# A change to a kernel

A Trainium2 kernel in raw Bass. Each change is traced through the code before it is run; then its result is given, and at the end why.

## The inputs

From the reference program:

~~~python
D_MODEL = 1024
BATCH = 1
SEQ = 512
DEPTH = 1
CHUNK = 64
EPS = 1e-6
GMLP_BLOCK = 128
GMLP_GROUPS = 4
GMLP_GROUP_DIM = 128
GMLP_WIDTH = GMLP_GROUPS * GMLP_GROUP_DIM
HG_HEADS = 8
HG_DK = 128
HG_DV = D_MODEL // HG_HEADS
HG_WIDTH = HG_HEADS * HG_DK
HG_VWIDTH = HG_HEADS * HG_DV
N_BRANCH = 2
D_FF = 4 * D_MODEL
IN_SPLITS = (GMLP_WIDTH, GMLP_WIDTH, HG_WIDTH, HG_WIDTH, HG_VWIDTH, HG_VWIDTH, D_MODEL, D_MODEL)
IN_COLS = sum(IN_SPLITS)
DEPTH_2 = 2
N_EVEN = (DEPTH_2 + 1) // 2
N_ODD = DEPTH_2 // 2
D_FF_2 = 2816
N_MOD = 9
ATT_HEADS = 4
ATT_QK_DIM = 64
ATT_V_DIM = 2 * ATT_QK_DIM
QK_COLS = ATT_HEADS * 2 * ATT_QK_DIM
ATT_WIDTH = ATT_HEADS * ATT_V_DIM
Q_BLOCK = 128
POOL_WINDOWS = (2, 4, 8, 16)
POOL_GROUPS = len(POOL_WINDOWS)
POOL_WIDTH = D_MODEL // 2
POOL_GROUP_DIM = POOL_WIDTH // POOL_GROUPS
AB_IN_WIDTH = 2 * QK_COLS + ATT_WIDTH + POOL_WIDTH
MIX_WIDTH = ATT_WIDTH + POOL_WIDTH
CONV_WIDTH = D_MODEL
CONV_K = 3
_drawn_inputs = setup_inputs
def setup_inputs(seed=0):
    out = dict(first_inputs(seed))
    for name, value in second_inputs(seed + 1).items():
        if name != "x":
            out[name + "_2"] = value
    return out
def setup_inputs(seed=0):
    import zlib
    import numpy as np
    out = dict(_drawn_inputs(seed))
    spreads = {}
    factors = {'gmlp_ln_g': 2.988,
     'gmlp_ln_b': 7.623,
     'hg_norm_g': 2.676,
     'qk_norm_g_2': 8.0,
     'lambda_q1_2': 64.0,
     'lambda_k1_2': 200.0,
     'lambda_q2_2': 4.299,
     'lambda_k2_2': 2.82,
     'subln_g_2': 2.913}
    for name, (base, spread) in spreads.items():
        noise = np.random.default_rng([zlib.crc32(name.encode()), seed]).standard_normal(out[name].shape)
        drawn = base * np.exp(spread * noise) if base else spread * noise
        out[name] = __import__('jax').numpy.asarray(drawn.astype(out[name].dtype))
    for name, factor in factors.items():
        out[name] = (out[name] * factor).astype(out[name].dtype)
    return out
~~~

## The kernel

This version passes the check below. Parts that the changes do not touch are left out, as marked.

~~~python
from contextlib import ExitStack
import concourse.bass as bass
from concourse import mybir
F32 = mybir.dt.float32
F32R = mybir.dt.float32r
I32 = mybir.dt.int32
U8 = mybir.dt.uint8
ALU = mybir.AluOpType
ACT = mybir.ActivationFunctionType
AX = mybir.AxisListType
ds = bass.ds
P = 128
EPS = 1e-6
class Steps:
    def __init__(self, sem, names, reps=1, base=0):
        self.sem, self.names, self.base, self.per = sem, list(names), base, len(names)
        assert len(set(self.names)) == self.per
        self.end = base + reps * self.per
        self.place = {n: k for k, n in enumerate(self.names)}
        self.cursor = 0
    def one(self, name):
        assert self.names[self.cursor % self.per] == name, (name, self.names[self.cursor % self.per])
        self.cursor += 1
        return 1
    def after(self, name, i=0):
        k = self.base + self.place[name] + 1
        return k + i * self.per if isinstance(i, int) else i * self.per + k
    def before(self, i=0):
        return self.base + i * self.per if isinstance(i, int) else i * self.per + self.base
# ... lines 30 to 37 left out
):
    _, S, D = x.shape
    DK = D // P
    NT = S // P
    PAN = 2 * P
    UNIT = DK * PAN
    GW = gmlp_ln_g.shape[1]
# ... lines 45 to 47 left out
    PAIRS = D // PAN
# ... lines 49 to 70 left out
    U_FFN = {}
# ... lines 72 to 91 left out
    n_seven = 0
# ... lines 93 to 97 left out
    with ctx:
# ... lines 99 to 107 left out
        def sem(name):
            return ctx.enter_context(nc.semaphore(name))
# ... lines 110 to 123 left out
        ev = sb("ev", [P, 2, 2 * S], F32)
# ... lines 125 to 189 left out
        gu = ar("gu", [P, GW // P, S], F32, 48)
# ... lines 191 to 215 left out
        QT = S // 2
        t_hi = ar("t_hi", [P, 3, 4, QT], F32R, 0)
        t_lo = ar("t_lo", [P, 3, 4, QT], F32R, 12)
        t_raw = ar("t_raw", [P, 3, 4, QT], F32, 12)
        x_hi = ar("x_hi", [P, 3, UNIT // 2], F32R, 24)
        x_lo = ar("x_lo", [P, 3, UNIT // 2], F32R, 36)
# ... lines 222 to 230 stand in the diff
            return in_ring(batch, w_lo, x_lo)
        def raw_block(s, n, k):
            return w_raw[:, s, :].rearrange("p (k n) -> p k n", n=PAN)[:, 4 * k:4 * k + 4, n * P:(n + 1) * P]
        def batch_raw(batch):
# ... lines 235 to 238 left out
            return w_raw[:, (batch - 4) % 2, (batch - 4) // 2 * (UNIT // 2):((batch - 4) // 2 + 1) * (UNIT // 2)]
# ... lines 240 to 243 left out
        def first_bank(s):
            return po[:, s, 0, 0:QT]
        def third_bank(s):
            return pm[:, 2 * s, 0:QT]
        def other_bank(s):
            return po[:, s, 1, 0:QT]
# ... lines 250 to 254 left out
        hi_done = sem("weight_hi_act")
        lo_done = sem("weight_lo_dve")
        chunk_done = sem("chunk_done")
# ... lines 258 to 279 left out
        s_mods = sem("mods")
        s_win = sem("windows_pool")
# ... lines 282 to 288 stand in the diff
        pre_pe = Steps(s_pre_pe, [f"x{j}{half}" for half in "ab" for j in range(QUADS)] + ["vec", "b0", "b1"])
        pre_dve = Steps(s_pre_dve, ["zero"] + [f"x{j}{half}" for half in "ab" for j in range(QUADS)]
# ... lines 291 to 340 left out
        hg_dve = Steps(s_h_dve, lv_names + ["kd0", "kd1", f"cp{LV}", f"cp{LAST}", "QQ0", "QQ1", "QQ2", "KD", "sql", "y1", "y2", "yl"],
                       reps=PAIRS, base=1)
# ... lines 343 to 348 left out
        mix_act = Steps(s_m_act, ["mh"], reps=PAIRS)
        mix_dve = Steps(s_m_dve, ["m", "ml"], reps=PAIRS, base=1)
        ff_act = Steps(s_f_act, [f"hi{v}" for v in range(4)], reps=FFG)
        ff_dve = Steps(s_f_dve, [f"{n}{v}" for v in range(4) for n in ("hid", "lo")], reps=FFG, base=1)
        ada = Steps(s_ada, [f"a{k}" for k in range(DK)], reps=2 * FFG)
        asum = Steps(s_asum, ["tr", "rd"], reps=2 * FFG)
        mod_pe = Steps(s_mod_pe, ["mod"], reps=2 * FFG)
        mod_dve = Steps(s_mod, ["mod"], reps=2 * FFG)
# ... lines 357 to 360 left out
        for l in range(2):
            for j in range(2):
                for g, n in enumerate(GROUPS):
# ... lines 364 to 372 stand in the diff
        t_dve = Steps(s_t_dve, ["step", "r1", "r3", "r2", "r4", "lo2", "lo3", "lo4", "lo1"], reps=len(SEVEN))
        t_act = Steps(s_t_act, ["hi2", "hi3", "hi4", "hi1"], reps=len(SEVEN))
# ... lines 375 to 427 left out
        cv_act = Steps(s_c_act, ["hi"], reps=PAIRS)
# ... lines 429 to 446 left out
        def taken(eng, un, banks=2):
# ... lines 448 to 540 left out
        def _(pool):
# ... lines 542 to 566 left out
            for o in range(2 * FFG * DK):
                l, g, k = o // (FFG * DK), o // DK % FFG, o % DK
                if o == 0:
                    pool.wait_ge(chunk_done, 2 * U_OUT)
# ... lines 571 to 599 left out
        def _(pe):
            def product(slot, un, kc, hi, lo, wait_k=None, ks=None, between=None):
# ... lines 602 to 608 left out
                for k, b in order:
# ... lines 610 to 622 left out
                    if k == ks[-1]:
                        mm.then_inc(chunk_done, 1)
            def product_tokens(slot, un, wait_k=None, between=None):
# ... lines 626 to 628 left out
                for t in range(NT):
# ... lines 630 to 641 left out
                    if t % 2 == 1:
                        mm.then_inc(chunk_done, 1)
            def last_gain(name):
                return sum_gain[:, :] if name == "00" else ones[:, :]
            def product_tail(slot, un, kc, hi, lo, name, wait_k=None):
                pe.wait_ge(lo_done, 2 * un + 1)
                pe.wait_ge(out_taken[slot], un + 2 - slot)
                for b, cols_ in ((0, slice(0, S)), (1, H[0]), (1, H[1])):
# ... lines 650 to 668 left out
                    else:
                        mm.then_inc(chunk_done, 1)
                pe.wait_ge(norm_dve[name].sem, norm_dve[name].after("add6b"))
                pe.matmul(pm[:, 1, H[1]], ones[:, :], ssq[:, H[1]], start=True, stop=False)
            def first_products(un, name):
# ... lines 674 to 690 left out
                def low_rows(ks):
                    for k in ks:
                        pe.wait_ge(norm_dve[name].sem, norm_dve[name].after(f"lo{k}"))
                        for b in range(2):
# ... lines 695 to 697 left out
                            if k == DK - 1:
                                mm.then_inc(chunk_done, 1)
# ... lines 700 to 724 left out
                for b in range(2):
# ... lines 726 to 728 left out
                    mm.then_inc(chunk_done, 1)
# ... lines 730 to 756 left out
            def sixteenth(slot, un, tokens, j):
# ... lines 758 to 777 left out
                if j % 8 == 7:
                    mm.then_inc(chunk_done, 1)
# ... lines 780 to 784 left out
            def pair(p, tokens):
                u0 = p * 4 + (U_HG + 4)
                def ahead(j0, j1):
                    for j in range(j0, j1):
                        m = j // 16
                        sixteenth(m % 2, u0 + m, m in tokens, j % 16)
# ... lines 791 to 883 left out
            def hidden_group(g, first=False, last=False):
# ... lines 885 to 889 left out
                for v in range(3 if last else 4):
                    product(v % 2, u0 + 4 + v, DK, b_hi, b_lo,
                            (lambda k: pe.wait_ge(s_f_dve, ff_dve.after(f"lo{k // 2}", g))) if v == 0 else None)
# ... lines 893 to 905 left out
            def last_down(u0, kc, wait_k):
# ... lines 907 to 920 left out
                for b, cols_ in ((0, slice(0, S)), (1, H[0]), (1, H[1])):
# ... lines 922 to 934 left out
                    else:
                        mm.then_inc(chunk_done, 1)
# ... lines 937 to 941 left out
            def block_product(o, batch, place, hi, lo, start=False):
                wh, wl = ring_hi(batch), ring_lo(batch)
                for k in range(4):
                    if batch <= 3:
                        c = slice(place * 4 * P + k * P, place * 4 * P + (k + 1) * P)
                    else:
                        c = slice(k * PAN + place * P, k * PAN + (place + 1) * P)
                    pe.matmul(o, wh[:, c], hi[:, k, :], start=(start and k == 0), stop=False, skip_group_check=True)
                    pe.matmul(o, wh[:, c], lo[:, k, :], start=False, stop=False, skip_group_check=True)
# ... lines 951 to 957 left out
            def seven_products(l, j, g, i):
                ug = U_FFN[l, j, g] + 2 * i
                w = SEVEN_FIRST[l, j, g] + i
# ... lines 961 to 986 stand in the diff
                    pe.wait_ge(s_t_dve, t_dve.after("lo1", e))
                block_product(other_bank(0), 4, 1, *t1, start=True)
                pe.wait_ge(s_y_dve, y_dve.after("c11u", w))
                block_product(first_bank(1), 3, 1, *t2).then_inc(s_y_pe, y_pe.one("p6u"))
                pe.wait_ge(s_y_act, y_act.after("u2g", w))
# ... lines 992 to 998 stand in the diff
                pe.wait_ge(s_y_act, y_act.after("u2u", w))
                block_product(first_bank(1), 5, 0, *t3).then_inc(s_y_pe, y_pe.one("p7u"))
                pe.wait_ge(lo_done, 2 * ug + 2)
                pe.wait_ge(s_y_act, y_act.after("u3g", w))
                if opening:
                    pe.wait_ge(s_t_dve, t_dve.after("lo4", e))
                block_product(first_bank(0), 6, 1, *t4).then_inc(s_y_pe, y_pe.one("p4g"))
                pe.wait_ge(s_y_dve, y_dve.after("c22g", w))
                block_product(other_bank(0), 6, 0, *b22).then_inc(chunk_done, 2)
                pe.wait_ge(lo_done, 2 * ug + 4)
# ... lines 1009 to 1011 left out
                block_product(other_bank(1), 7, 0, *b22).then_inc(chunk_done, 2)
            def ffn(l, j):
                name = f"{l}{2 * j}"
                then = {(0, 0): "01", (0, 1): "10", (1, 0): "11"}.get((l, j))
                for g, n in enumerate(GROUPS):
# ... lines 1017 to 1031 left out
                    wait_k = lambda k: pe.wait_ge(s_w_dve, ffn_dve[l, j, g].after("lo", k // 2))
# ... lines 1033 to 1088 left out
            def heads_step(un, j):
# ... lines 1090 to 1099 left out
                if k == DK - 1:
                    mm.then_inc(chunk_done, 1)
            def values_step(un, j):
# ... lines 1103 to 1114 left out
                if j % 8 == 7:
                    mm.then_inc(chunk_done, 1)
            OUT_ORDER = [4, 5, 6, 7, 0, 1, 2, 3]
            def mixed_step(j):
# ... lines 1119 to 1130 left out
                if j >= 14:
                    mm.then_inc(chunk_done, 1)
# ... lines 1133 to 1171 left out
            def next_mixed(ks):
                for k in ks:
# ... lines 1174 to 1180 left out
                    if k == 3:
                        mm.then_inc(chunk_done, 1)
# ... lines 1183 to 1268 left out
            mm.then_inc(chunk_done, 1)
# ... lines 1270 to 1276 left out
            down(U_CO, DK, lambda k: pe.wait_ge(s_c_dve, cv_dve.after(f"lo{k // 2}0")), "12")
            ffn(1, 1)
        @block.scalar
        def _(act):
            def done(un):
                act.wait_ge(chunk_done, at(un, 2, 2))
            def weight_hi(un, halves=(0, 1), s=0):
                for h in halves:
                    part = slice(h * UNIT // 2, (h + 1) * UNIT // 2)
                    if h == 0:
                        act.wait_ge(raw_landed[s], at(un - s, 8, 16))
                        if not (isinstance(un, int) and un < 2):
                            act.wait_ge(chunk_done, at(un, 2, -2))
# ... lines 1290 to 1458 left out
            def output_gate_step(p, step):
# ... lines 1460 to 1463 left out
                elif step == "lo":
                    act.wait_ge(s_h_act, hg_act.after("eo", p))
                    act.activation(flat(stats[:, :, :]), flat(stats[:, :, :]), ACT.Ln, bias=one_col[:, :])\
                        .then_inc(s_h_act, hg_act.one("lo"))
                else:
                    act.wait_ge(s_h_act, hg_act.after("lo", p))
                    act.activation(flat(stats[:, :, :]), flat(stats[:, :, :]), ACT.Exp, scale=-1.0)\
                        .then_inc(s_h_act, hg_act.one("ro"))
            def gelu_staged():
# ... lines 1473 to 1482 left out
                act.activation(flat(gu[:, 0:2, :]), ev[:, 0, :], ACT.Gelu).then_inc(s_g_act, gm_act.one("gu0"))
            def pair(p, more):
# ... lines 1485 to 1522 left out
                for h in range(2):
                    for j in range(NT - 1):
                        for i in range(j + 1, NT):
# ... lines 1526 to 1528 left out
                            if i == j + 1:
                                ins = act.activation(dst, src, ACT.Exp)
                            else:
# ... lines 1532 to 1536 left out
                                ins = act.activation(dst, src, ACT.Exp, bias=between)
                            ins.then_inc(s_h_act, hg_act.one(f"x{h}{j}{i}"))
# ... lines 1539 to 1587 left out
            act.activation(flat(gu[:, 2:4, :]), flat(sq[:, :, :]), ACT.Gelu).then_inc(s_g_act, gm_act.one("gu1"))
# ... lines 1589 to 1620 left out
            def hidden_group(g, last=False):
                for k in range(DK):
# ... lines 1623 to 1632 left out
                    elif not last:
# ... lines 1634 to 1637 left out
            def block_hi(batch, l, j, g, i):
                ug = U_FFN[l, j, g] + 2 * i
                w = SEVEN_FIRST[l, j, g] + i
                head = i == seven_from(l, j, g)
# ... lines 1642 to 1657 stand in the diff
                e = SEVEN.index((l, j))
                shift = norm_cols(f"{l}{2 * j}")[1]
                act.wait_ge(s_t_dve, t_dve.after("r4", e))
                for k in range(4):
                    ins = act.activation(t_hi[:, 0, k, :], t_raw[:, 0, k, :], ACT.Identity, bias=shift[:, 4 + k:5 + k])
                ins.then_inc(s_t_act, t_act.one("hi2"))
                for k in range(4):
                    ins = act.activation(t_hi[:, 1, k, :], t_raw[:, 1, k, :], ACT.Identity, bias=small[:, 40 + k:41 + k])
                ins.then_inc(s_t_act, t_act.one("hi3"))
                act.activation(t_hi[:, 2], t_raw[:, 2], ACT.Copy).then_inc(s_t_act, t_act.one("hi4"))
            def first_sum_hi(l, j):
                act.wait_ge(chunk_done, 2 * (U_FFN[l, j, 0] + 2 * PLAIN_PAIRS))
# ... lines 1670 to 1673 left out
            def seven_taken(l, j, g, i):
                un = U_FFN[l, j, g] + 2 * i
                w = SEVEN_FIRST[l, j, g] + i
                head = i == seven_from(l, j, g)
                more = i + 1 < GROUPS[g] // 2
                def ahead(batch):
                    if more:
                        block_hi(batch, l, j, g, i + 1)
                def kept(step, s, q, after):
                    act.wait_ge(s_y_pe, y_pe.after(after, w))
                    act.activation(ev[:, 1, q * QT:(q + 1) * QT], first_bank(s), ACT.Copy)\
                        .then_inc(s_y_act, y_act.one(step))
                if not head:
                    act.wait_ge(s_y_dve, y_dve.after("c12g", w - 1))
                kept("u1g", 0, 0, "p1g")
                if not head:
                    act.wait_ge(s_y_dve, y_dve.after("mul1", w - 1))
                    hidden_hi(l, j, g, i - 1)
                    act.wait_ge(s_y_dve, y_dve.after("c12u", w - 1))
                elif g == 0:
# ... lines 1694 to 1707 stand in the diff
                kept("u3u", 1, 3, "p7u")
                ahead(4)
                act.wait_ge(s_y_pe, y_pe.after("p4g", w))
                act.activation(ev[:, 0, 2 * QT:3 * QT], first_bank(0), ACT.Silu).then_inc(s_y_act, y_act.one("silu21"))
                ahead(5)
                ahead(6)
                if not more:
                    next_hi(un + 3, 1)
                act.wait_ge(s_y_dve, y_dve.after("c22g", w))
                act.activation(ev[:, 0, 3 * QT:4 * QT], ev[:, 0, 3 * QT:4 * QT], ACT.Silu)\
                    .then_inc(s_y_act, y_act.one("silu22"))
                ahead(7)
                act.wait_ge(s_y_dve, y_dve.after("c12g", w))
                act.activation(ev[:, 0, 0:2 * QT], ev[:, 0, 0:2 * QT], ACT.Silu).then_inc(s_y_act, y_act.one("silu1"))
                if not more:
                    act.wait_ge(s_y_dve, y_dve.after("mul1", w))
                    hidden_hi(l, j, g, i)
            def next_hi(un, s):
                act.wait_ge(raw_landed[s], 8 * (un - s) + 16)
                for h in range(2):
                    part = slice(h * UNIT // 2, (h + 1) * UNIT // 2)
                    act.activation(w_hi[:, s, part], w_raw[:, s, part], ACT.Copy).then_inc(hi_done, 1)
            def seven_group(l, j, g, n):
                for i in range(seven_from(l, j, g)):
                    un = U_FFN[l, j, g] + 2 * i
                    done(un)
                    if i == 0:
                        act.wait_ge(s_t_dve, t_dve.after("r4", SEVEN.index((l, j))))
                    act.activation(ev[:, 0, :], po[:, 0, :, :].rearrange("p b n -> p (b n)"), ACT.Silu)\
                        .then_inc(out_taken[0], 2)
                    if i + 1 < PLAIN_PAIRS:
# ... lines 1739 to 1741 left out
                        hidden_hi(l, j, g, i)
                        weight_hi(un + 3, (1,), s=1)
# ... lines 1744 to 1750 stand in the diff
                    seven_taken(l, j, g, i)
# ... lines 1752 to 1758 stand in the diff
                for g, n in enumerate(GROUPS):
                    if (l, j) in SEVEN:
# ... lines 1761 to 1950 left out
        def _(dve):
            def done(un):
                dve.wait_ge(chunk_done, at(un, 2, 2))
            def weight_lo(un, halves=(0, 1), s=0):
                for h in halves:
                    part = slice(h * UNIT // 2, (h + 1) * UNIT // 2)
                    dve.wait_ge(hi_done, at(un, 2, h + 1))
                    dve.tensor_tensor(w_lo[:, s, part], w_raw[:, s, part], w_hi[:, s, part].bitcast(F32),
                                      ALU.subtract).then_inc(lo_done, 1)
            def add_squares(name, chunks):
                na, nd = norm_act[name], norm_dve[name]
                for k in chunks:
# ... lines 1963 to 1965 left out
                    if name == "00" and k == 0:
                        ins = dve.tensor_scalar(ssq[:, :], sq[:, 0, :], square_gain[:, 0:1], None, ALU.mult)
                    elif name == "00":
                        ins = dve.scalar_tensor_tensor(ssq[:, :], sq[:, k % 2, :], square_gain[:, k:k + 1], ssq[:, :],
                                                       ALU.mult, ALU.add)
                    elif k == 0:
                        ins = dve.tensor_copy(ssq[:, :], sq[:, 0, :])
                    else:
                        ins = dve.tensor_tensor(ssq[:, :], ssq[:, :], sq[:, k % 2, :], ALU.add)
                    ins.then_inc(nd.sem, nd.one(f"add{k}"))
                    if name == "00":
                        add_plain(k)
            def add_plain(k):
                dve.wait_ge(s_n_act, norm_act["00"].after(f"sq{k}" if k < DK - 1 else "sq7b"))
                if k:
                    dve.wait_ge(s_fin_dve, fin_dve.after(f"p{k - 1}"))
                    ins = dve.tensor_tensor(plain_ssq, plain_ssq, sq[:, k % 2, :], ALU.add)
                else:
                    ins = dve.tensor_copy(plain_ssq, sq[:, 0, :])
                ins.then_inc(s_fin_dve, fin_dve.one(f"p{k}"))
            def add_sixth(name):
                na, nd = norm_act[name], norm_dve[name]
                dve.wait_ge(nd.sem, nd.after(f"add{DK - 3}"))
                for c, step in zip(H, (f"add{DK - 2}", "add6b")):
                    dve.wait_ge(s_n_act, na.after(f"sq{DK - 2}"))
                    if name == "00":
                        ins = dve.scalar_tensor_tensor(ssq[:, c], sq[:, 0, c], square_gain[:, DK - 2:DK - 1], ssq[:, c],
                                                       ALU.mult, ALU.add)
                    else:
                        ins = dve.tensor_tensor(ssq[:, c], ssq[:, c], sq[:, 0, c], ALU.add)
                    ins.then_inc(nd.sem, nd.one(step))
                if name == "00":
                    add_plain(DK - 2)
            def norm_halves(name, u0, rest):
# ... lines 2000 to 2016 left out
                for k in range(DK):
# ... lines 2018 to 2020 left out
                    dve.scalar_tensor_tensor(a_lo[:, k, :], rows[k], shift[:, k:k + 1], a_hi[:, k, :].bitcast(F32),
                                             ALU.add, ALU.subtract).then_inc(nd.sem, nd.one(f"lo{k}"))
                weight_lo(u0 + 5, s=1)
            def residual(u0, gates=None, then=None, more=True, beside=None, ahead=None):
                for v in range(4):
# ... lines 2026 to 2036 left out
                    dve.wait_ge(chunk_done, 2 * (u0 + v) + 1)
                    gated(0).then_inc(out_taken[s], 1)
                    if v == 3 and then in TAIL:
# ... lines 2040 to 2042 left out
                        def rest():
                            dve.wait_ge(chunk_done, 2 * (u0 + 3) + 2)
# ... lines 2045 to 2047 left out
                    dve.wait_ge(chunk_done, 2 * (u0 + v) + 2)
# ... lines 2049 to 2065 left out
            def first_norm():
# ... lines 2067 to 2089 left out
                for k in range(DK):
                    dve.wait_ge(s_n_act, na.after(f"hi{k}b"))
                    dve.tensor_tensor(a_lo[:, k, :], rows[k], a_hi[:, k, :].bitcast(F32), ALU.subtract)\
                        .then_inc(nd.sem, nd.one(f"lo{k}"))
# ... lines 2094 to 2105 left out
            def halves(buf, h):
# ... lines 2107 to 2338 left out
            def add_ada(q, k):
                dve.wait_ge(ada_landed[k % 2], at(q, 8 * DK, 16 * (k // 2 + 1)))
                if k == 0:
                    if not isinstance(q, int) or q > 0:
                        dve.wait_ge(s_asum, asum.after("tr", q - 1))
                    ins = dve.tensor_scalar(ada_acc[:, :], ada_in[:, 0, :], c_act[:, 0:1], None, ALU.mult)
                else:
                    dve.wait_ge(s_ada, ada.after(f"a{k - 1}", q))
                    ins = dve.scalar_tensor_tensor(ada_acc[:, :], ada_in[:, k % 2, :], c_act[:, k:k + 1],
                                                   ada_acc[:, :], ALU.mult, ALU.add)
                ins.then_inc(s_ada, ada.one(f"a{k}"))
# ... lines 2350 to 2388 left out
            def hidden_group(g, first=False, last=False):
                for k in range(4 if last else DK):
                    un = g * 8 + U_FF + k
                    s = k % 2
                    if k < 4:
                        dve.wait_ge(out_taken[s], un + (4 - s))
                        dve.wait_ge(s_f_dve, ff_dve.after(f"lo{k - 1}", g) if k else ff_dve.before(g))
# ... lines 2396 to 2399 left out
                        dve.tensor_tensor(b_lo[:, 2 * k:2 * k + 2, :].rearrange("p b n -> p (b n)"), hid[:, :],
                                          b_hi[:, 2 * k:2 * k + 2, :].rearrange("p b n -> p (b n)").bitcast(F32),
                                          ALU.subtract).then_inc(s_f_dve, ff_dve.one(f"lo{k}"))
# ... lines 2403 to 2455 left out
            def last_residual(u0):
# ... lines 2457 to 2467 left out
                for v in range(3):
                    dve.wait_ge(out_taken[v % 2], u0 + v - v % 2 + 2)
                    for b in range(2):
                        dve.wait_ge(chunk_done, 2 * (u0 + v) + 1 + b)
# ... lines 2472 to 2476 left out
                dve.wait_ge(chunk_done, 2 * (u0 + 3) + 1)
# ... lines 2478 to 2481 left out
                dve.wait_ge(chunk_done, 2 * (u0 + 3) + 2)
# ... lines 2483 to 2485 left out
                dve.tensor_copy(ev[:, 1, S:2 * S], pm[:, 3, :]).then_inc(s_o_dve, out_dve.one("e3b"))
            def block_lo(batch, l, j, g, i):
# ... lines 2488 to 2500 stand in the diff
                w = SEVEN_FIRST[l, j, g] + i
# ... lines 2502 to 2519 stand in the diff
                dve.tensor_tensor(small[:, 40:44], shift[:, 4:8], shift[:, 0:4], ALU.subtract)\
                    .then_inc(s_t_dve, t_dve.one("step"))
                dve.wait_ge(s_n_dve, norm_dve[f"{l}{2 * j}"].after(f"t{DK - 1}b"))
                def both(step, out_, a, b, op):
                    for m in range(2):
                        ins = dve.tensor_tensor(out_(m), a(m), b(m), op)
                    ins.then_inc(s_t_dve, t_dve.one(step))
# ... lines 2527 to 2536 left out
            def sums_lo(l, j):
                e = SEVEN.index((l, j))
                shift = norm_cols(f"{l}{2 * j}")[1]
                dve.wait_ge(s_t_act, t_act.after("hi2", e))
                for k in range(4):
                    ins = dve.scalar_tensor_tensor(t_lo[:, 0, k, :], t_raw[:, 0, k, :], shift[:, 4 + k:5 + k],
                                                   t_hi[:, 0, k, :].bitcast(F32), ALU.add, ALU.subtract)
                ins.then_inc(s_t_dve, t_dve.one("lo2"))
                dve.wait_ge(s_t_act, t_act.after("hi3", e))
                for k in range(4):
                    ins = dve.scalar_tensor_tensor(t_lo[:, 1, k, :], t_raw[:, 1, k, :], small[:, 40 + k:41 + k],
                                                   t_hi[:, 1, k, :].bitcast(F32), ALU.add, ALU.subtract)
                ins.then_inc(s_t_dve, t_dve.one("lo3"))
                dve.wait_ge(s_t_act, t_act.after("hi4", e))
                dve.tensor_tensor(t_lo[:, 2], t_raw[:, 2], t_hi[:, 2].bitcast(F32), ALU.subtract)\
                    .then_inc(s_t_dve, t_dve.one("lo4"))
            def first_sum_lo(l, j):
                dve.wait_ge(s_t_act, t_act.after("hi1", SEVEN.index((l, j))))
                dve.tensor_tensor(a_lo[:, 0:4, H[1]], t1_raw, a_hi[:, 0:4, H[1]].bitcast(F32), ALU.subtract)\
                    .then_inc(s_t_dve, t_dve.one("lo1"))
            def hidden_lo(l, j, g, i):
                dve.wait_ge(s_w_act, ffn_act[l, j, g].after("hi", i))
                dve.tensor_tensor(b_lo[:, 2 * i:2 * i + 2, :].rearrange("p b n -> p (b n)"), hid[:, :],
                                  b_hi[:, 2 * i:2 * i + 2, :].rearrange("p b n -> p (b n)").bitcast(F32),
                                  ALU.subtract).then_inc(s_w_dve, ffn_dve[l, j, g].one("lo"))
            def seven_taken(l, j, g, i):
                un = U_FFN[l, j, g] + 2 * i
                w = SEVEN_FIRST[l, j, g] + i
                head = i == seven_from(l, j, g)
                more = i + 1 < GROUPS[g] // 2
                count = 2 * (i + 1 - seven_from(l, j, g))
                def lo(batch):
                    if more:
                        block_lo(batch, l, j, g, i + 1)
# ... lines 2571 to 2573 left out
                def first_block(c, out_):
                    s = "gu".index(c)
                    dve.wait_ge(s_y_act, y_act.after("u1" + c, w))
                    dve.wait_ge(s_y_pe, y_pe.after("p2" + c, w))
                    dve.tensor_tensor(out_, ev[:, 1, 2 * s * QT:(2 * s + 1) * QT], third_bank(s), ALU.add)\
                        .then_inc(s_y_dve, y_dve.one("c11" + c))
                def fourth_block(c, out_):
                    s = "gu".index(c)
                    dve.wait_ge(s_y_act, y_act.after("u3" + c, w))
                    dve.tensor_tensor(out_, ev[:, 1, (2 * s + 1) * QT:(2 * s + 2) * QT], other_bank(s), ALU.add)\
                        .then_inc(s_y_dve, y_dve.one("c22" + c))
                def second_block(c, out_):
                    s = "gu".index(c)
                    done(un + s)
                    dve.tensor_tensor(out_, ev[:, 1, 2 * s * QT:(2 * s + 1) * QT], other_bank(s), ALU.add)\
                        .then_inc(s_y_dve, y_dve.one("c12" + c))
                if not head:
                    dve.wait_ge(s_y_dve, y_dve.after("mul1", w - 1))
# ... lines 2592 to 2619 stand in the diff
                second_block("g", ev[:, 0, QT:2 * QT])
                dve.wait_ge(s_y_pe, y_pe.after("p4u", w))
                dve.wait_ge(s_y_act, y_act.after("silu21", w))
                dve.tensor_tensor(hid[:, 2 * QT:3 * QT], ev[:, 0, 2 * QT:3 * QT], first_bank(1), ALU.mult)\
# ... lines 2624 to 2626 left out
                dve.tensor_tensor(hid[:, 3 * QT:4 * QT], hid[:, 3 * QT:4 * QT], ev[:, 0, 3 * QT:4 * QT], ALU.mult)\
                    .then_inc(s_y_dve, y_dve.one("mul22"))
                if not more:
                    dve.wait_ge(s_y_dve, y_dve.after("c12g", w))
                    dve.sem_inc(out_taken[0], count)
                    weight_lo(un + 3, s=1)
                second_block("u", hid[:, QT:2 * QT])
                if not more:
                    dve.wait_ge(s_y_dve, y_dve.after("c12u", w))
                    dve.sem_inc(out_taken[1], count)
                lo(7)
                dve.wait_ge(s_y_act, y_act.after("silu1", w))
                dve.wait_ge(s_y_dve, y_dve.after("c12u", w))
                dve.tensor_tensor(hid[:, 0:2 * QT], hid[:, 0:2 * QT], ev[:, 0, 0:2 * QT], ALU.mult)\
# ... lines 2641 to 2657 stand in the diff
                for i in range(seven_from(l, j, g)):
# ... lines 2659 to 2670 stand in the diff
                    dve.wait_ge(out_taken[0], un + 4)
                    dve.wait_ge(s_w_dve, ffn_dve[l, j, g].before(i))
                    dve.tensor_tensor(hid[:, :], ev[:, 0, :], po[:, 1, :, :].rearrange("p b n -> p (b n)"),
# ... lines 2674 to 2680 stand in the diff
                    hidden_lo(l, j, g, i)
                    weight_lo(un + 3, (1,), s=1)
# ... lines 2683 to 2686 left out
            def ffn(l, j, before):
                for g, n in enumerate(GROUPS):
                    fd, fa = ffn_dve[l, j, g], ffn_act[l, j, g]
                    m0 = U_FFN[l, j, g] - U_FFN[l, j, 0]
                    def pair(i, ada):
# ... lines 2692 to 2705 left out
                        dve.tensor_tensor(b_lo[:, ds(i * 2, 2), :].rearrange("p b n -> p (b n)"), hid[:, :],
                                          b_hi[:, ds(i * 2, 2), :].rearrange("p b n -> p (b n)").bitcast(F32),
                                          ALU.subtract).then_inc(s_w_dve, fd.one("lo"))
# ... lines 2709 to 2725 left out
                    residual(U_FFN[l, j, g] + n, gate[:, 3 * l + 2 * j, :],
# ... lines 2727 to 2729 left out
                             ahead=(lambda v: blocks_ahead(v, l, j, g + 1))
# ... lines 2731 to 2735 left out
            for k in range(15):
                ins = dve.memset(small[:, 16 + k:17 + k], 1.0 / (k + 1))
            ins.then_inc(s_a_dve, at_dve.one("inv"))
# ... lines 2739 to 2892 left out
            for it in range(PAIRS):
# ... lines 2894 to 2900 left out
                for j in range(3):
                    for b in range(2):
                        wcol = cols[:, C_CONV + j * DK + 2 * it + b:C_CONV + j * DK + 2 * it + b + 1]
                        if j == 0:
                            ins = dve.tensor_scalar(cy[:, b, :], cv[:, b, 0:S], wcol, None, ALU.mult)
                        else:
                            dve.wait_ge(s_c_dve, cv_dve.after(f"y{j - 1}{it}{b}"))
                            ins = dve.scalar_tensor_tensor(cy[:, b, :], cv[:, b, j:S + j], wcol, cy[:, b, :],
                                                           ALU.mult, ALU.add)
                        ins.then_inc(s_c_dve, cv_dve.one(f"y{j}{it}{b}"))
# ... lines 2911 to 2916 left out
                dve.tensor_tensor(b_lo[:, 2 * it:2 * it + 2, :].rearrange("p b n -> p (b n)"), hid[:, :],
                                  b_hi[:, 2 * it:2 * it + 2, :].rearrange("p b n -> p (b n)").bitcast(F32),
                                  ALU.subtract).then_inc(s_c_dve, cv_dve.one(f"lo{it}0"))
# ... lines 2920 to 2946 left out
~~~

## The check

Each version is built for the chip and then run in the instruction-level simulator with its race detector on. The run must end, and the outputs must be finite and agree with the reference within bounds. A version can fail by a data race, a semaphore race, a deadlock, NaN or inf, wrong values, a read of memory that it has not written, or a refusal by the build. The simulator fills memory that was never written with NaN and refuses most reads of bytes that still belong to an earlier tile.

## Change 1, to the kernel above

~~~diff
--- before.py
+++ after.py
@@ -222,9 +222,10 @@
         row_pairs = [nt[:, :, :]] + [b.rearrange("p (two n) -> p two n", two=2) for b in (ev[:, 0, :], ev[:, 1, :], hid[:, :])]
         t1_raw = sq[:, :, :].rearrange("p a (two n) -> p (a two) n", two=2)
         def in_ring(batch, main, extra):
-            if batch <= 4:
-                return main[:, (batch - 1) // 2, (batch - 1) % 2 * (UNIT // 2):(batch - 1) % 2 * (UNIT // 2) + UNIT // 2]
-            return extra[:, batch - 5, :]
+            if 4 <= batch <= 6:
+                return extra[:, batch - 4, :]
+            place = (1, 2, 3, 7).index(batch)
+            return main[:, place // 2, place % 2 * (UNIT // 2):place % 2 * (UNIT // 2) + UNIT // 2]
         def ring_hi(batch):
             return in_ring(batch, w_hi, x_hi)
         def ring_lo(batch):
@@ -282,7 +283,9 @@
         s_w_act, s_w_dve = sem("ffn_act"), sem("ffn_dve")
         s_a_act, s_a_dve, s_a_pe = sem("at_act"), sem("at_dve"), sem("at_pe")
         s_c_act, s_c_dve = sem("cv_act"), sem("cv_dve")
-        s_x_act, s_x_dve = sem("blocks_hi_act"), sem("blocks_lo_dve")
+        s_x_act = [sem(f"block_hi_act{b}") for b in range(1, 6)]
+        s_x_dve = [sem(f"block_lo_dve{b}") for b in range(1, 6)]
+        s_x_sum = sem("block_sums_dve")
         s_y_act, s_y_dve, s_y_pe = sem("seven_act"), sem("seven_dve"), sem("seven_pe")
         s_t_act, s_t_dve = sem("token_sums_act"), sem("token_sums_dve")
         s_o_pe, s_o_dve, s_o_act = sem("out_pe"), sem("out_dve"), sem("out_act")
@@ -364,9 +367,9 @@
                     ffn_act[l, j, g] = Steps(s_w_act, ["hi"], reps=n // 2, base=ba)
                     ffn_dve[l, j, g] = Steps(s_w_dve, ["lo"], reps=n // 2, base=bd)
                     ba, bd = ffn_act[l, j, g].end, ffn_dve[l, j, g].end
-        x_act = Steps(s_x_act, [f"hi{b}" for b in range(1, 6)], reps=n_seven)
-        x_dve = Steps(s_x_dve, ["lo1", "s3g", "s2g", "s4g", "s1g", "lo2", "s3u", "s2u", "s4u", "s1u", "lo3", "lo4", "lo5"],
-                      reps=n_seven)
+        x_act = [Steps(s_x_act[b], ["hi"], reps=n_seven) for b in range(5)]
+        x_dve = [Steps(s_x_dve[b], ["lo"], reps=n_seven) for b in range(5)]
+        x_sum = Steps(s_x_sum, [f"s{m}{c}" for c in "gu" for m in (3, 2, 4, 1)], reps=n_seven)
         y_act = Steps(s_y_act, ["u1g", "u1u", "u2g", "u2u", "u3g", "u3u", "silu21", "silu22", "silu1"], reps=n_seven)
         y_dve = Steps(s_y_dve, ["c11g", "c11u", "c22g", "c22u", "c12g", "mul21", "mul22", "c12u", "mul1"], reps=n_seven)
         y_pe = Steps(s_y_pe, ["p1g", "p2g", "p1u", "p2u", "p6g", "p6u", "p7g", "p7u", "p4g", "p4u"], reps=n_seven)
@@ -961,26 +964,26 @@
                 e = SEVEN.index((l, j))
                 head = i == seven_from(l, j, g)
                 opening = head and g == 0
-                pe.wait_ge(s_x_dve, x_dve.after("lo1", w))
+                pe.wait_ge(s_x_dve[0], x_dve[0].after("lo", w))
                 if head:
                     pe.wait_ge(out_taken[0], ug + 2)
                 else:
                     pe.wait_ge(s_y_act, y_act.after("silu21", w - 1))
                 block_product(first_bank(0), 1, 0, *b11, start=True).then_inc(s_y_pe, y_pe.one("p1g"))
                 block_product(third_bank(0), 1, 1, *b21, start=True).then_inc(s_y_pe, y_pe.one("p2g"))
-                pe.wait_ge(s_x_dve, x_dve.after("lo2", w))
+                pe.wait_ge(s_x_dve[1], x_dve[1].after("lo", w))
                 if head:
                     pe.wait_ge(out_taken[1], ug + 2)
                 else:
                     pe.wait_ge(s_y_dve, y_dve.after("mul21", w - 1))
                 block_product(first_bank(1), 2, 0, *b11, start=True).then_inc(s_y_pe, y_pe.one("p1u"))
                 block_product(third_bank(1), 2, 1, *b21, start=True).then_inc(s_y_pe, y_pe.one("p2u"))
-                pe.wait_ge(s_x_dve, x_dve.after("lo3", w))
+                pe.wait_ge(s_x_dve[2], x_dve[2].after("lo", w))
                 pe.wait_ge(s_y_dve, y_dve.after("c11g", w))
                 if opening:
                     pe.wait_ge(s_t_dve, t_dve.after("lo2", e))
                 block_product(first_bank(0), 3, 0, *t2).then_inc(s_y_pe, y_pe.one("p6g"))
-                pe.wait_ge(s_x_dve, x_dve.after("lo4", w))
+                pe.wait_ge(s_x_dve[3], x_dve[3].after("lo", w))
                 if not head:
                     pe.wait_ge(s_y_dve, y_dve.after("c12g", w - 1))
                 if opening:
@@ -992,7 +995,7 @@
                 if opening:
                     pe.wait_ge(s_t_dve, t_dve.after("lo3", e))
                 block_product(first_bank(0), 4, 0, *t3).then_inc(s_y_pe, y_pe.one("p7g"))
-                pe.wait_ge(s_x_dve, x_dve.after("lo5", w))
+                pe.wait_ge(s_x_dve[4], x_dve[4].after("lo", w))
                 if not head:
                     pe.wait_ge(s_y_dve, y_dve.after("c12u", w - 1))
                 block_product(other_bank(1), 5, 1, *t1, start=True)
@@ -1642,16 +1645,16 @@
                 if batch <= 2:
                     act.wait_ge(raw_landed[batch - 1], 8 * ug + 16)
                 else:
-                    act.wait_ge(s_x_dve, x_dve.after({3: "s2u", 4: "s1g", 5: "s1u", 6: "s4g", 7: "s4u"}[batch], w))
-                if head and batch <= 4:
-                    act.wait_ge(chunk_done, 2 * ug - 2 + 2 * (batch > 2))
-                elif not head and batch <= 5:
+                    act.wait_ge(s_x_sum, x_sum.after({3: "s2u", 4: "s1g", 5: "s1u", 6: "s4g", 7: "s4u"}[batch], w))
+                if head:
+                    act.wait_ge(chunk_done, 2 * ug - 2 + 2 * (batch in (3, 7)))
+                elif batch <= 5:
                     act.wait_ge(s_y_pe, y_pe.after({1: "p2g", 2: "p2u", 3: "p6u", 4: "p7g", 5: "p7u"}[batch], w - 1))
-                elif not head:
+                else:
                     act.wait_ge(chunk_done, 2 * ug - 2 + 2 * (batch - 6))
                 ins = act.activation(batch_out(ring_hi(batch), batch), batch_raw(batch), ACT.Copy)
                 if batch <= 5:
-                    ins.then_inc(s_x_act, x_act.one(f"hi{batch}"))
+                    ins.then_inc(s_x_act[batch - 1], x_act[batch - 1].one("hi"))
                 else:
                     ins.then_inc(hi_done, 2)
             def sums_hi(l, j):
@@ -1694,14 +1697,14 @@
                     act.wait_ge(out_taken[1], un + 2)
                     hidden_hi(l, j, g, i - 1)
                 kept("u1u", 1, 2, "p1u")
-                if head:
-                    for batch in range(5, 8):
-                        block_hi(batch, l, j, g, i)
                 ahead(1)
                 kept("u2g", 0, 0, "p6g")
-                ahead(2)
+                if not head:
+                    ahead(2)
                 kept("u2u", 1, 2, "p6u")
                 kept("u3g", 0, 1, "p7g")
+                if head:
+                    ahead(2)
                 if not more:
                     next_hi(un + 2, 0)
                 ahead(3)
@@ -1744,7 +1747,7 @@
                         if i == 0:
                             sums_hi(l, j)
                         continue
-                    for batch in range(1, 5):
+                    for batch in (1, 2, 4, 6, 5, 3, 7):
                         block_hi(batch, l, j, g, i + 1)
                     first_sum_hi(l, j)
                 for i in range(seven_from(l, j, g), n // 2):
@@ -1752,7 +1755,7 @@
                 if g + 1 < len(GROUPS):
                     for v in range(2):
                         weight_hi(U_FFN[l, j, g] + n + v + 2, s=v % 2)
-                    for batch in range(1, 5):
+                    for batch in (1, 2, 4, 6, 5, 3, 7):
                         block_hi(batch, l, j, g + 1, 0)
             def ffn(l, j, before):
                 norm_halves(f"{l}{2 * j}", before)
@@ -2488,13 +2491,13 @@
                 ug = U_FFN[l, j, g] + 2 * i
                 w = SEVEN_FIRST[l, j, g] + i
                 if batch <= 5:
-                    dve.wait_ge(s_x_act, x_act.after(f"hi{batch}", w))
+                    dve.wait_ge(s_x_act[batch - 1], x_act[batch - 1].after("hi", w))
                 else:
                     dve.wait_ge(hi_done, 2 * ug + 2 + 2 * (batch - 6))
                 ins = dve.tensor_tensor(batch_out(ring_lo(batch), batch), batch_raw(batch),
                                         batch_out(ring_hi(batch), batch).bitcast(F32), ALU.subtract)
                 if batch <= 5:
-                    ins.then_inc(s_x_dve, x_dve.one(f"lo{batch}"))
+                    ins.then_inc(s_x_dve[batch - 1], x_dve[batch - 1].one("lo"))
                 else:
                     ins.then_inc(lo_done, 2)
             def block_sum(step, l, j, g, i):
@@ -2502,18 +2505,18 @@
                 c = step[-1]
                 s = "gu".index(c)
                 if step[:2] == "s3":
-                    dve.wait_ge(s_x_dve, x_dve.after("lo1" if c == "g" else "lo2", w))
+                    dve.wait_ge(s_x_dve[s], x_dve[s].after("lo", w))
                     out_, a, b, op = raw_block(s, 0, 0), raw_block(s, 0, 0), raw_block(s, 1, 0), ALU.subtract
                 elif step[:2] == "s2":
-                    dve.wait_ge(s_x_dve, x_dve.after("s3" + c, w))
+                    dve.wait_ge(s_x_sum, x_sum.after("s3" + c, w))
                     out_, a, b, op = sum_block(s), raw_block(s, 1, 1), raw_block(s, 0, 0), ALU.subtract
                 elif step[:2] == "s4":
-                    dve.wait_ge(s_x_dve, x_dve.after("s2" + c, w))
+                    dve.wait_ge(s_x_sum, x_sum.after("s2" + c, w))
                     out_, a, b, op = raw_block(s, 0, 1), raw_block(s, 0, 1), sum_block(s), ALU.subtract
                 else:
-                    dve.wait_ge(s_x_dve, x_dve.after("s3" + c, w))
+                    dve.wait_ge(s_x_sum, x_sum.after("s3" + c, w))
                     out_, a, b, op = raw_block(s, 1, 0), raw_block(s, 1, 0), raw_block(s, 1, 1), ALU.add
-                dve.tensor_tensor(out_, a, b, op).then_inc(s_x_dve, x_dve.one(step))
+                dve.tensor_tensor(out_, a, b, op).then_inc(s_x_sum, x_sum.one(step))
             def raw_sums(l, j):
                 e = SEVEN.index((l, j))
                 shift = norm_cols(f"{l}{2 * j}")[1]
@@ -2592,28 +2595,34 @@
                 else:
                     dve.wait_ge(out_taken[1], un + 2)
                 first_block("g", ev[:, 0, 0:QT])
+                if head:
+                    block_lo(5, l, j, g, i)
+                    block_lo(7, l, j, g, i)
                 if not head or g == 0:
                     hidden_lo(l, j, g, i - 1)
                 dve.wait_ge(s_w_dve, ffn_dve[l, j, g].before(i))
                 first_block("u", hid[:, 0:QT])
-                if head:
-                    for batch in range(5, 8):
-                        block_lo(batch, l, j, g, i)
                 lo(1)
                 total("s3g")
                 total("s2g")
                 total("s4g")
                 total("s1g")
+                if head:
+                    fourth_block("g", ev[:, 0, 3 * QT:4 * QT])
                 lo(2)
                 total("s3u")
                 total("s2u")
-                fourth_block("g", ev[:, 0, 3 * QT:4 * QT])
+                if not head:
+                    fourth_block("g", ev[:, 0, 3 * QT:4 * QT])
                 total("s4u")
                 total("s1u")
                 if not more:
                     weight_lo(un + 2, s=0)
-                lo(3)
+                if not head:
+                    lo(3)
                 fourth_block("u", hid[:, 3 * QT:4 * QT])
+                if head:
+                    lo(3)
                 lo(4)
                 lo(5)
                 lo(6)
@@ -2641,17 +2650,20 @@
                     .then_inc(s_y_dve, y_dve.one("mul1"))
                 if not more:
                     hidden_lo(l, j, g, i)
+            def opening_blocks(l, j, g, i):
+                block_lo(1, l, j, g, i)
+                for step in ("s3g", "s2g", "s4g", "s1g"):
+                    block_sum(step, l, j, g, i)
+                block_lo(2, l, j, g, i)
+                block_lo(4, l, j, g, i)
+                block_lo(6, l, j, g, i)
+                for step in ("s3u", "s2u", "s4u", "s1u"):
+                    block_sum(step, l, j, g, i)
             def blocks_ahead(v, l, j, g):
                 if v == 2:
-                    block_lo(1, l, j, g, 0)
-                    for step in ("s3g", "s2g", "s4g", "s1g"):
-                        block_sum(step, l, j, g, 0)
-                    block_lo(2, l, j, g, 0)
-                    for step in ("s3u", "s2u", "s4u", "s1u"):
-                        block_sum(step, l, j, g, 0)
+                    opening_blocks(l, j, g, 0)
                 else:
                     block_lo(3, l, j, g, 0)
-                    block_lo(4, l, j, g, 0)
             def seven_group(l, j, g, n):
                 if g == 0:
                     raw_sums(l, j)
@@ -2659,12 +2671,7 @@
                     un = U_FFN[l, j, g] + 2 * i
                     last = i + 1 == PLAIN_PAIRS
                     if last:
-                        block_lo(1, l, j, g, i + 1)
-                        for step in ("s3g", "s2g", "s4g", "s1g"):
-                            block_sum(step, l, j, g, i + 1)
-                        block_lo(2, l, j, g, i + 1)
-                        for step in ("s3u", "s2u", "s4u", "s1u"):
-                            block_sum(step, l, j, g, i + 1)
+                        opening_blocks(l, j, g, i + 1)
                     else:
                         weight_lo(un + 2, s=0)
                     done(un + 1)
@@ -2674,7 +2681,6 @@
                                       ALU.mult).then_inc(out_taken[1], 2)
                     if last:
                         block_lo(3, l, j, g, i + 1)
-                        block_lo(4, l, j, g, i + 1)
                         first_sum_lo(l, j)
                         continue
                     weight_lo(un + 3, (0,), s=1)
~~~

### Trace

1. Hunks in order.
 - `in_ring`: batches 4, 5, 6 go to `x_hi`/`x_lo` places 0, 1, 2. Batches 1, 2, 3, 7 go to `w_hi`/`w_lo` as (slot 0, half 0), (slot 0, half 1), (slot 1, half 0), (slot 1, half 1).
 - `s_x_act`, `s_x_dve` become lists of five semaphores; `s_x_sum` is new.
 - `x_act`, `x_dve` are lists of one-name Steps; `x_sum` has eight names.
 - `seven_products`: five waits renamed to `x_dve[b]`.
 - `block_hi`: sum waits on `x_sum`; head waits `2 * ug - 2 + 2 * (batch in (3, 7))`; increments per batch.
 - ACT `seven_taken`: head blocks 5..7 removed, `ahead(2)` moved for the head.
 - ACT `seven_group`: order (1, 2, 4, 6, 5, 3, 7), in two places.
 - `block_lo`, `block_sum`: renamed semaphores.
 - DVE `seven_taken`: 5 and 7 written after `first_block("g")`; `fourth_block("g")` and `lo(3)` moved for the head.
 - `opening_blocks` is new, used by `blocks_ahead` and `seven_group`; `block_lo(4)` moves into it.

2. Indices of the ring. `UNIT // 2` is 1024 columns. `(1, 2, 3, 7).index(7)` is 3, giving slot 1, columns 1024..2047. `batch - 4` for 4..6 gives 0..2, and `x_hi` has three places. All in bounds.

3. Do the Steps names agree with the order of `one` calls? `x_sum` expects s3g, s2g, s4g, s1g, s3u, s2u, s4u, s1u. `opening_blocks` and the `total(...)` calls issue that order. Per-batch Steps have one name each. `y_dve` still sees c11g, c11u, c22g, c22u in the head, since `fourth_block("g")` follows `first_block("u")`. The assertions hold.

4. Are the head's `hi_done` and `lo_done` counts kept? Take `ug`: before it both stand at 2ug, the last plain pair or the down units being finished. ACT now issues 6 before 7, giving 2ug+2 and 2ug+4; `block_lo` waits `2 * ug + 2 + 2 * (batch - 6)`, which matches. On DVE, 6 comes in `opening_blocks` and 7 in `seven_taken`, still before any `weight_lo(un + 2, s=0)`. PE asks `2 * ug + 2` for 6 and `2 * ug + 4` for 7. Counts agree.

5. Can the opening deadlock? hi4 waits "s1g" and hi6 waits "s4g"; DVE issues both sums before `block_lo(4)` and `block_lo(6)`. hi5 waits "s1u", hi3 "s2u", hi7 "s4u", all in `opening_blocks`; the DVE does not wait on them until later. hi7 waits `chunk_done` 2ug, which `first_sum_hi` at g = 0 asks for anyway. In the head, the early `fourth_block("g")` needs u3g, which ACT now issues before `ahead(2)`. It also needs p7g, whose block 4 and first blocks precede it. No cycle appears.

6. Is an earlier write into the rings safe at the head? Batches 1 and 2 overwrite main slot 0, last used by unit ug-2; `chunk_done >= 2 * ug - 2` covers it. Batches 3 and 7 overwrite slot 1, used by unit ug-1; 2ug covers it. Batches 4, 5, 6 overwrite `x_hi`; in a later group `2 * ug - 2` lies past all of the previous group's seven-product chunks, so those reads are finished. What occupied that arena range before the first head is in lines left out.

7. Middle pairs: block_hi(4, i+1) waits "p7g" of w-1; PE reads batch 4 in `block_product(other_bank(0), 4, 1, ...)` and then p7g. Batch 5 likewise with "p7u". Batch 6 waits `chunk_done` 2ug'-2, where ug' = ug+2, that is 2ug+2: met by the increment of 2 on `block_product(other_bank(0), 6, 0, *b22)`. Batch 7 waits 2ug', i.e. 2ug+4, the last product of the pair. So every reuse by `ahead` is ordered after PE's reads; matmuls complete in program order, as the Trainium skill's TensorE page states.

8. The last pair of a group (`more` false) reuses the main ring through `next_hi`, not `block_hi`. The question is whether its waits follow the new placement. `next_hi(un + 2, 0)` writes slot 0, batches 1 and 2. ACT has by then waited p7g, later than p1g..p2u on PE. Closed.

9. `next_hi(un + 3, 1)` writes `w_hi[:, 1, part]` for both halves. Slot 1 used to hold batches 3 and 4; it now holds 3 and 7. What ACT has waited for before it: `act.wait_ge(s_y_pe, y_pe.after("p4g", w))`, then silu21, then `ahead(5)` and `ahead(6)`, which do nothing here, then `raw_landed[1]` at `8 * (un + 2) + 16`.
 PE after p4g still runs: wait c22g, `block_product(other_bank(0), 6, 0, *b22)`, `pe.wait_ge(lo_done, 2 * ug + 4)`, lines left out (the remaining step "p4u" belongs there), and `block_product(other_bank(1), 7, 0, *b22).then_inc(chunk_done, 2)`. That last product reads `wh` and `wl` of batch 7, slot 1 half 1. Batch 4's last read came before p4g, so p4g guarded the old layout. For batch 7 it guards nothing.

10. Does `raw_landed[1]` close it? That semaphore reports a DMA into `w_raw`, whose old contents are free once hi and lo of batches 5 and 7 are made; nothing in that requires a finished matmul of this last pair. The issuing lines are left out, so an extra gate there cannot be excluded. In the head, 5 and 7 are made early in `seven_taken`, so a refill can be early too. With only the printed waits, ACT's write of half 1 is unordered with PE's read.

11. The lo side: `weight_lo(un + 3, s=1)` follows the wait for c12g. `second_block("g")` has `done(un)`, which is `chunk_done >= 2un+2`, set by the batch 6 product. `w_lo[:, 1, half 1]` is therefore overwritten after that product while `block_product(..., 7, 0, ...)` needs 2un+4 to be finished. `hi_done` orders it only behind `next_hi`. The DVE reaches `done(un + 1)` in `second_block("u")`, which comes after the write. So the low ring has the same unordered pair.

12. Weighing. The counters, new semaphores, head and middle reuse hold. The last pair of every group moves batch 7 into slot 1 half 1 while `next_hi(un + 3, 1)` and `weight_lo(un + 3, s=1)` keep guards made for batch 4. ACT and DVE overwrite operands TensorE still has to read. The race detector should report this before any value is compared; wrong values would be the secondary consequence. The forecast is a data race on `w_hi`/`w_lo` slot 1.

Verdict before the run: it fails with a data race (chance of passing: 7 in 100).

### Result

The version failed with a data race.

~~~text
RaceCondition: Single-core race (core 0)
WRITE(w_hi_51) without proper synchronization with prior op READ(w_hi_51) which is PE instruction #7284, but this WRITE is only synchronized with PE instructions through #7270.
Prior Instruction I-7314 :  PE Matmult out=[dt.float32@po_set+1024:[[2048, 128], [1, 256]]] in=[dt.float32r@t_lo_130_set+2048:[[3072, 128], [1, 256]], dt.float32r@w_hi_51_set+3200:[[4096, 128], [1, 128]]] start_tensor_calc=False stop_tensor_calc=False tile_size=(128, 128) tile_position=(0, 0) 
Current Instruction I-16434 : ACT Activation out=[dt.float32r@w_hi_51_set+3072:[[4096, 128], [1, 1024]]] in=[dt.float32@w_raw_50_set+3072:[[4096, 128], [1, 1024]], 0, 1, 0] func=ActivationFunctionType.Copy  update:S[weight_hi_act]++1
~~~

## Trying a fix

Step 9 found this fault. The ACT write at `w_hi_51+3072` is slot 1, half 1, in `next_hi(un + 3, 1)`. PE #7284 reads +3200, batch 7's second column block against `t_lo`, later than the p4g guard. `done(un + 1)` on ACT supplies the order, and `hi_done` passes it to step 11's `weight_lo`.

~~~diff
--- before.py
+++ after.py
@@ -1716,4 +1716,5 @@
                 ahead(6)
                 if not more:
+                    done(un + 1)
                     next_hi(un + 3, 1)
                 act.wait_ge(s_y_dve, y_dve.after("c22g", w))
~~~

`done(un + 1)` asks for `chunk_done` 2un+4, raised by the last batch 7 product, so every read of slot 1 precedes the writes of `w_hi` and, through `hi_done`, of `w_lo`. The new risk is a cycle: PE's printed needs there, c22g and `lo_done`, and the likely u3u and c22u, do not depend on the work ACT now delays. No count changes. A hidden fault in the earlier use of `x_hi` or in a later group's opening remains possible but less likely. Chance of passing: 77 in 100.

The patched version passed the check.

The run confirms that the added wait clears the reported race and hides no second fault from the check; the patched version was not run on a chip. The patch cures the fault, and no printed place is left to mend. It gives up overlap: half 0, whose batch 3 reads end before p4g, waits as well, and so do the two later Silu steps. That c22u and u3u bring no cycle rested on left-out lines.

## Why change 1 failed

The rule is that a writer into a ring place must wait for the last TensorE read of the block that now lives there. Before the change that half held batch 4, whose reads end with p7g, and batch 7 lay in `x_hi`, so the wait for "p4g" was enough. The rule comes from the code and the message. The Trainium skill's architecture page calls unsynchronised access by independent engines a real hazard, so a chip could load overwritten weights; not run.

The trace in hindsight. Steps 9 and 11 decided it and hold. Step 9 quoted the final place 0 product as the reader; the message names place 1, likely the p4u product that the step assigned to left-out lines. Step 10 left open an unseen gate on the refill; the message settles that none orders this write. Step 11's `w_lo` pair was not reported; by the printed waits it is real. Before `weight_lo(un + 3, s=1)` the DVE waits for `done(un)`, that is 2un+2, and then for "p4u", a wait that step 11 does not mention. Neither covers `block_product(other_bank(1), 7, 0, *b22)`, which brings `chunk_done` to 2un+4. The patched version orders it through `hi_done`.

To carry over. When a change moves a block to another place in a weight ring, list every later writer of that place, here `next_hi` and `weight_lo` at the group's end, and check that its wait covers the new tenant's last TensorE read.
